# A change to a kernel

A Trainium2 kernel in raw Bass. Each change is traced through the code before it is run; then its result is given, and at the end why.

## The inputs

From the reference program:

~~~python
D_MODEL = 2048
BATCH = 1
SEQ = 256
DEPTH = 1
EPS = 1e-6
SSD_WIDTH = D_MODEL // 2
SSD_HEAD_DIM = 64
SSD_HEADS = SSD_WIDTH // SSD_HEAD_DIM
SSD_GROUPS = 2
SSD_STATE = 128
SSD_CONV = 4
SSD_CHUNK = 128
ATT_WIDTH = D_MODEL - SSD_WIDTH
ATT_HEAD_DIM = 128
ATT_HEADS = ATT_WIDTH // ATT_HEAD_DIM
ATT_KV_HEADS = 4
IDX_HEADS = 16
IDX_HEAD_DIM = 64
IDX_TOPK_MAX = 256
Q_BLOCK = 128
D_FF = 4 * D_MODEL
MIX_WIDTH = SSD_WIDTH + ATT_WIDTH
DT_COL_SCALE = 0.1
N_Z = SSD_WIDTH
N_BC = SSD_GROUPS * SSD_STATE
CONV_CH = SSD_WIDTH + 2 * N_BC
N_DT = SSD_HEADS
N_Q = ATT_HEADS * ATT_HEAD_DIM
N_KV = ATT_KV_HEADS * ATT_HEAD_DIM
N_QI = IDX_HEADS * IDX_HEAD_DIM
N_KI = IDX_HEAD_DIM
N_WI = IDX_HEADS
IN_SIZES = (N_Z, CONV_CH, N_DT, N_Q, N_KV, N_KV, N_QI, N_KI, N_WI)
IN_WIDTH = N_Z + CONV_CH + N_DT + N_Q + 2 * N_KV + N_QI + N_KI + N_WI
NSA_HEADS = 8
NSA_KV_GROUPS = 2
NSA_HPG = NSA_HEADS // NSA_KV_GROUPS
NSA_HEAD_DIM = 128
NSA_WIDTH = NSA_HEADS * NSA_HEAD_DIM
def setup_inputs(seed=0):
    out = dict(first_inputs(seed))
    for name, value in second_inputs(seed + 1).items():
        if name != "x":
            out[name + "_2"] = value
    return out
def setup_inputs(seed=0):
    import zlib
    import numpy as np
    out = dict(_drawn_inputs(seed))
    spreads = {}
    factors = {'conv_b': 6.872,
     'g_ssd': 4.369,
     'g_q': 8.0,
     'g_k': 8.0,
     'g_kidx': 4.367,
     'g_mlp': 3.142,
     'ln1_w_2': 8.0,
     'cmp_pe_k_2': 114.632,
     'cmp_pe_v_2': 145.752,
     'cmp_w1_k_2': 2.863,
     'cmp_w2_k_2': 3.009,
     'gdn_norm_w_2': 23.385,
     'ln2_w_2': 17.614,
     'ln_f_w_2': 21.956,
     'rel_table_2': 20.045}
    for name, (base, spread) in spreads.items():
        noise = np.random.default_rng([zlib.crc32(name.encode()), seed]).standard_normal(out[name].shape)
        drawn = base * np.exp(spread * noise) if base else spread * noise
        out[name] = jnp.asarray(drawn.astype(out[name].dtype))
    for name, factor in factors.items():
        out[name] = (out[name] * factor).astype(out[name].dtype)
    return out
~~~

## The kernel

This version passes the check below. Parts that the changes do not touch are left out, as marked.

~~~python
from contextlib import ExitStack
import numpy as np
import concourse.bass as bass
from concourse import mybir
F32 = mybir.dt.float32
F32R = mybir.dt.float32r
ALU = mybir.AluOpType
ACT = mybir.ActivationFunctionType
AX_X = mybir.AxisListType.X
P = 128
D = 2048
S = 256
KD = D // P
FF = 4 * D
EPS = 1e-6
NEG = -1e30
PICKED = -3e38
SSD_W, SSD_HEADS, SSD_GROUPS = 1024, 16, 2
# ... lines 19 to 21 left out
IDX_HEADS, IDX_DIM, TOPK = 16, 64, 64
# ... lines 23 to 29 left out
BLOCK = 512
# ... lines 31 to 34 left out
UNITS = 4
# ... lines 36 to 42 left out
def constants():
# ... lines 44 to 46 left out
    m = {
        "ident": r == c,
        "twice": (r % (2 * N_CMP) == c) & (r < 4 * N_CMP),
        "upto": r <= c,
        "upto64": (r <= c) & same,
        "ones64": same,
        "neg_after": np.where(r <= c, 0.0, NEG),
# ... lines 54 to 68 left out
def steps(*names):
    return {name: n + 1 for n, name in enumerate(names)}
DEC = dict(pe=steps("sums"), dve=steps("biased", "dt", "adt", "acum", "last", "rows"),
           act=steps("abs", "exp", "a", "ln", "grown", "grown2"))
# ... lines 73 to 81 stand in the diff
CMP = dict(pe=steps("turned", "out"), act=steps("rows", "gelu", "out"))
NSA = dict(pe=steps("logits", "turned", "turned_c", "out"),
           dve=steps("masked", "top", "inv", "gated", "normed", "copied_c", "lo"), act=steps("exp", "copied", "hi"))
def delta_steps():
    pe, dve, act = [], [], []
    for p in range(2):
        pe += [f"decay{p}", f"kk{p}", f"turn{p}"]
        dve += [f"neg{p}", f"kk{p}", f"e_in{p}", f"e{p}", f"qk{p}"]
        act += [f"exp{p}", f"grown{p}", f"d{p}"]
# ... lines 91 to 101 left out
    return dict(pe=steps(*pe), dve=steps(*dve), act=steps(*act))
DELTA = delta_steps()
# ... lines 104 to 133 left out
def rounds(n):
    for _ in range(n):
        yield
# ... lines 137 to 151 left out
def split(ap, n):
    return ap.rearrange("p (a b) -> p a b", a=n)
def wide(ap, n):
    return ap.unsqueeze(2).to_broadcast([ap.shape[0], ap.shape[1], n])
def over(ap, n):
    return ap.unsqueeze(1).to_broadcast([ap.shape[0], n, ap.shape[1]])
# ... lines 158 to 163 left out
    def add(name, first, n, in_turns=False):
# ... lines 165 to 216 left out
def build(nc, t_in, x_out, bias_rows, x_kept, decay_rows):
    with ExitStack() as ctx:
# ... lines 219 to 235 left out
        psum = [ctx.enter_context(nc.psum_tensor(f"bank{i}", [P, 512], F32)) for i in range(8)]
# ... lines 237 to 239 left out
        def mat(name):
            i = MATS.index(name)
            return mats[:, i * P:(i + 1) * P]
        vec_at, at = {}, 0
# ... lines 244 to 248 left out
        def places(at, *sizes):
            out = []
            for n in sizes:
                assert at + n <= ARENA
                out.append(arena[:, at:at + n])
                at += n
            return out, at
        (small, dt, adt, acum, tmp, ea, dstate), kept_1 = places(0, 66, 32, 32, 32, 32, 16, 16)
        (qiT, kiT, sq0, sq1, root_1, conv_acc_1, score0, score1, sel0, sel1, best, relu0, relu1, wi, pt0, pt1, st0,
         st1), at = places(kept_1, QI_T * S, 2 * S, 512, 512, 512, 512, P, S, P, S, 8, 512, 512, 32, 512, 512, 8, 8)
# ... lines 259 to 262 left out
        rel = arena[0:REL_BUCKETS + 1, hot_at + 2 * S:hot_at + 2 * S + NSA_HEADS]
        rows = arena[0:NSA_HEADS, X_AT - 2 * S:X_AT]
        qT, kT = arena[:, X_AT:X_AT + Q_T * S], arena[:, X_AT + Q_T * S:X_AT + (Q_T + K_T) * S]
        val = arena[:, X_AT + (Q_T + K_T) * S:ARENA]
# ... lines 267 to 278 stand in the diff
        (sqa, sqb, root_m, relu_a, relu_b, relu_c), at = places(0, 512, 512, S, 512, 512, 512)
        sq_m, relu_m = [sqa, sqb], [relu_a, relu_b, relu_c]
        sq_total, *sq_bufs = [arena[:, X_AT - 512 * n:X_AT - 512 * (n - 1)] for n in (1, 2, 3)]
        (bias, gdn_in0, gdn_z0, gab, gates, beta), keep2 = places(
# ... lines 283 to 285 left out
        bias3, gab3 = split(bias, NSA_HEADS), split(gab, 2)
        (w_cmp2, vsvw, sqc, sqd, root_2, conv_acc_2), shared_at = places(keep2, 4 * P, 1024, 512, 512, 512, 512)
        sq_2 = [sqc, sqd]
        blocks, _ = places(shared_at, CMP_BLOCK * 2 * N_CMP, CMP_BLOCK * 2 * N_CMP)
        (hid0, hid1, kcmpT, vcmp, pc0, pc1, cst, nst0, nst1), at = places(
# ... lines 291 to 296 left out
        (np0, np1, npt0, npt1), _ = places(shared_at, 512, 512, 640, 640)
# ... lines 298 to 306 left out
        (state, conv_acc_3, d_all), at = places(0, HALF_HEADS * P, 512, 512)
        assert at <= first_half_at
        (eg,), at = places(keep2, HALF_HEADS * S)
# ... lines 310 to 347 left out
        def block_of(c, n):
            return x_tok[c][:, BLOCK * n:BLOCK * (n + 1)]
# ... lines 350 to 361 left out
        decays_spread = [[sem(f"decays_spread{c}_{n}") for n in range(2)] for c in range(2)]
# ... lines 363 to 377 left out
        dec_pe, dec_dve, dec_act = sem("decay_sums"), sem("decay_vector"), sem("decay_scalar")
# ... lines 379 to 382 left out
        x_back, x_saved, cmp2_loaded, grid_loaded, out_written = (
            sem("x_back"), sem("x_saved"), sem("w_cmp2_loaded"), sem("bias_grid_loaded"), sem("out_written"))
        prep_pe, prep_dve, prep_act = sem("ssd_prep_pe"), sem("ssd_prep_dve"), sem("ssd_prep_act")
        out_pe, out_dve, out_act = [[sem(f"ssd_out{c}_{n}") for c in range(2)] for n in ("pe", "dve", "act")]
# ... lines 387 to 409 left out
        y_dve, y_act = sem("y_scaled_vector"), sem("y_scaled_scalar")
# ... lines 411 to 414 left out
        def _(e):
# ... lines 416 to 550 left out
            def ssd_decays():
                yield from rounds(8)
                e.wait_ge(dec_dve, DEC["dve"]["adt"])
# ... lines 554 to 556 left out
                e.matmul(psum[5][0:32, 256:256 + P], adt, mat("upto"), start=True, stop=True).then_inc(dec_pe, 1)
# ... lines 558 to 572 left out
            def attention(c):
                A = ATT
                yield from rounds(3 * c)
                for it, (qb, h0) in enumerate(att_batches[c::2]):
                    nk, nh = P * (qb + 1), 4 // (qb + 1)
                    bank = [psum[3 + 2 * c + (it + n) % 2] for n in range(3)]
                    if it == 0:
                        e.wait_ge(head_scaled, 7)
                        e.wait_ge(score_relu, 2 * QI_T)
                        e.wait_ge(dec_dve, DEC["dve"]["last"])
# ... lines 583 to 610 left out
            def ssd_prepare():
# ... lines 612 to 614 left out
                for n in range(4):
                    c, g = n // 2, n % 2
                    e.wait_ge(conv_silu_done, 4 * g + 4)
                    for j in range(4):
                        done = e.transpose(psum[3 + n][:, j * P:(j + 1) * P], tile(xbcT, 4 * g + j)[:, c * P:(c + 1) * P],
                                           mat("ident"))
                    done.then_inc(prep_pe, 1)
# ... lines 622 to 624 left out
                e.wait_ge(prep_dve, A["dve"]["xdt0"])
                for g in range(2):
                    done = e.transpose(psum[3][:, g * P:(g + 1) * P], tile(xbcT, 8 + g)[:, 0:P], mat("ident"))
                done.then_inc(prep_pe, 1)
                e.wait_ge(prep_dve, A["dve"]["xdt1"])
# ... lines 630 to 634 left out
                done.then_inc(prep_pe, 1)
                yield
                e.wait_ge(prep_dve, A["dve"]["xdt3"])
                e.wait_ge(prep_act, A["act"]["b"])
                for g in range(2):
                    e.matmul(psum[5 + g][:, :], b_tok[:, g * P:(g + 1) * P], xds[:, 512 * g:512 * g + 512], start=True,
                             stop=True).then_inc(prep_pe, 1)
                    yield
            def ssd_output(c):
                A = OUT[c]
# ... lines 645 to 651 stand in the diff
                        e.wait_ge(out_dve[c], n_dve * (q4 - 1) + A["dve"]["y"])
                    e.wait_ge(out_dve[c], n_dve * q4 + A["dve"]["scaled"])
                    for j in range(2):
                        ch = 2 * q4 + j
                        out = y_bank[:, j * 2 * P:(j + 1) * 2 * P]
                        done = e.matmul(out, xdt[c][:, ch * P:(ch + 1) * P], dec[c][q4 % 2][:, j * 2 * P:(j + 1) * 2 * P], start=True,
                                        stop=c == 0)
                        if c == 1:
                            done = e.matmul(out, state_T[:, ch * P:(ch + 1) * P], c_dec[:, j * 2 * P:(j + 1) * 2 * P],
# ... lines 661 to 663 left out
            def ssd_gate():
                A = GATE["act"]
                yield from rounds(3)
                for g in range(2):
                    for j in range(2):
                        e.wait_ge(gate_act, A[f"sq{g}{j}"])
                        e.matmul(psum[6 + g][:, 0:S], ones[:, :], ysq[g][j][:, 0:S], start=j == 0, stop=False)
                        done = e.matmul(psum[6 + g][:, 0:S], ones[:, :], ysq[g][j][:, S:2 * S], start=False, stop=j == 1)
# ... lines 672 to 779 left out
            def gdn_decays():
                e.wait_ge(gdec_dve, DEC["dve"]["adt"])
                e.matmul(psum[6][:, 0:16], mat("upto64"), graw, start=True, stop=True)
                e.matmul(psum[6][:, 16:32], mat("ones64"), graw, start=True, stop=True).then_inc(gdec_pe, 1)
# ... lines 784 to 1042 left out
        def _(e):
            unit = use = made = 0
            def split_to(n):
                nonlocal made
                while made < min(n, UNIT_AT["end"]):
                    p, half = unit_of[made]
                    i = made % UNITS
                    e.wait_ge(unit_hi, made + 1)
                    if made // 2 == UNIT_AT["gab"] // 2:
                        hi, w = split(w_hi[:, i, :], UNIT_K), ring[:, p % PIECES, half * UNIT:(half + 1) * UNIT]
                        e.tensor_tensor(hi[:, :, 64:104], split(w, UNIT_K)[:, :, 0:40], hi[:, :, 0:40].bitcast(F32),
                                        ALU.subtract).then_inc(unit_lo, 1)
                        made += 1
                        continue
                    e.tensor_tensor(w_lo[:, i, :], ring[:, p % PIECES, half * UNIT:(half + 1) * UNIT],
                                    w_hi[:, i, :].bitcast(F32), ALU.subtract).then_inc(unit_lo, 1)
                    made += 1
# ... lines 1060 to 1119 left out
            def gained(t, gain, dst):
                nonlocal n_xg
                e.wait_ge(xg_hi, n_xg + 1)
                e.scalar_tensor_tensor(out=tile(dst[:, 1, :], t), in0=tile(xT, t), scalar=vec(gain, t),
                                       in1=tile(dst[:, 0, :], t).bitcast(F32), op0=ALU.mult,
                                       op1=ALU.subtract).then_inc(xg_lo, 1)
# ... lines 1126 to 1183 left out
            def scoring():
# ... lines 1185 to 1201 left out
                for qb in range(2):
                    n = qb * P
                    e.wait_ge(score_added, 4 * QI_T)
                    e.tensor_tensor(score[qb][:, n:n + P], score[qb][:, n:n + P], mat("neg_before"),
# ... lines 1206 to 1218 left out
                    e.tensor_tensor(sel_neg[qb][:, n:n + P], sel_neg[qb][:, n:n + P], mat("neg_before"),
# ... lines 1220 to 1222 left out
            def ssd_decays():
                V, A = DEC["dve"], DEC["act"]
                e.tensor_tensor(split(dt, 2), dtwi[:, :, 0:16], over(vec("dt_bias", 0, 16), 2), ALU.add).then_inc(dec_dve, 1)
                yield from rounds(3)
                e.wait_ge(dec_act, A["ln"])
                e.scalar_tensor_tensor(out=dt, in0=dt, scalar=0.0, in1=tmp, op0=ALU.max, op1=ALU.add).then_inc(dec_dve, 1)
                e.wait_ge(dec_dve, V["dt"])
                e.wait_ge(dec_act, A["a"])
                e.scalar_tensor_tensor(out=split(adt, 2), in0=split(dt, 2), scalar=-1.0, in1=over(ea, 2), op0=ALU.mult,
# ... lines 1232 to 1240 stand in the diff
                V, A = ATT["dve"], ATT["act"]
                pr, st = relu_buf[c], (st0, st1)[c]
                yield from rounds(3 * c + 1)
                e.wait_ge(score_added, 4 * QI_T)
                for it, (qb, h0) in enumerate(att_batches[c::2]):
# ... lines 1246 to 1248 left out
                    if it == 0:
                        e.wait_ge(select_steps, 2 + 2 * (3 + 2 * (TOPK // 8)))
                    e.wait_ge(att_pe[c], 3 * it + ATT["pe"]["logits"])
                    e.scalar_tensor_tensor(out=split(pr, nh), in0=split(bank[0][:, :], nh), scalar=SCALE,
# ... lines 1253 to 1265 stand in the diff
                    e.tensor_tensor(dst[1], split(bank[2][:, 0:nh * P], nh), dst[0].bitcast(F32),
                                    ALU.subtract).then_inc(att_dve[c], 1)
                    yield
            def gained_residual(gain, dst):
# ... lines 1270 to 1306 left out
            def ssd_prepare():
# ... lines 1308 to 1310 left out
                e.wait_ge(dec_act, DEC["act"]["grown"])
                for n in range(4):
                    c, g = n // 2, n % 2
                    dst = xdt[c][:, 512 * g:512 * g + 512]
                    e.wait_ge(prep_pe, n + 1)
                    e.wait_ge(dec_dve, DEC["dve"]["dt"])
                    e.tensor_tensor(split(dst, 8), split(psum[3 + n][:, :], 8),
                                    wide(dt[:, 16 * c + 8 * g:16 * c + 8 * g + 8], 64), ALU.mult).then_inc(prep_dve, 1)
                    if c == 0:
                        e.wait_ge(prep_dve, PREP["dve"][f"xdt{n}"])
# ... lines 1321 to 1327 stand in the diff
                yield from rounds(c)
# ... lines 1329 to 1349 stand in the diff
                        for half in range(2):
                            p = slice(64 * half, 64 * half + 64)
                            xs_ = tile(xbcT, ch)[p, c * P:(c + 1) * P]
                            done = e.scalar_tensor_tensor(out=xs_, in0=xs_, scalar=vec("d_skip", ch)[p, :],
# ... lines 1354 to 1360 stand in the diff
                    e.wait_ge(out_dve[c], 4 * len(OUT[c]["dve"]))
                for g in range(2):
                    for j in range(2):
                        n = 2 * g + j
# ... lines 1365 to 1369 left out
                for g in range(2):
                    root = gate_root[:, g * S:(g + 1) * S]
# ... lines 1372 to 1379 left out
                    for j in range(2):
                        n = 2 * g + j
                        e.wait_ge(gate_act, A[f"hi{g}{j}"])
                        e.tensor_tensor(pair(mix_lo, n), pair(zT, n), pair(mix_hi, n).bitcast(F32),
                                        ALU.subtract).then_inc(gate_dve, 1)
# ... lines 1385 to 1393 left out
            def relu_scaled(t):
                nonlocal n_up, use
                buf = relu_m[n_up % 3]
                add_half(tile(buf, t % 2), psum[use % 3], bank_read[use % 3])
                if t % 2:
# ... lines 1399 to 1404 stand in the diff
                    e.scalar_tensor_tensor(out=split(buf, 2), in0=split(buf, 2), scalar=0.0, in1=over(root_m, 2), op0=ALU.max,
                                           op1=ALU.mult).then_inc(up_scaled, 1)
                    n_up += 1
                use += 1
            def squared_lo(n, hid):
                e.wait_ge(up_hi, n + 1)
                e.tensor_tensor(pair(hid[:, 1, :], n % 8), relu_m[n % 3], pair(hid[:, 0, :], n % 8).bitcast(F32),
                                ALU.subtract).then_inc(up_lo, 1)
            def up_tiles(first, hid):
                nonlocal unit
                for t in range(first, KD):
                    for i in range(2):
                        split_to(unit + UNITS)
# ... lines 1418 to 1425 left out
            def down_blocks(f):
                nonlocal unit
                for n in range(D // BLOCK):
                    b = f * (D // BLOCK) + n
                    for i in range(8):
                        split_to(unit + UNITS)
                        unit += 1
                        if f == FF // D - 1 and n > 0 and i == 4:
                            e.wait_ge(ln_loaded, 16)
                            e.wait_ge(tok_squared, 2 * n)
                            for c in range(2):
                                e.tensor_tensor(block_of(c, n - 1), block_of(c, n - 1),
                                                ln_rows[:, BLOCK * (n - 1):BLOCK * n], ALU.mult).then_inc(tok_gained, 1)
# ... lines 1439 to 1447 left out
            def mlp(hid, evacuate=None):
                nonlocal unit
                for f in range(FF // D):
# ... lines 1451 to 1458 left out
                    else:
                        drain(project(16, 2, residual if f < FF // D - 1 else evacuate))
# ... lines 1461 to 1464 left out
            def compress_blocks(m):
# ... lines 1466 to 1475 left out
                e.tensor_tensor(blocks_r[m][:, :, 2 * N_CMP:], split(blocks[m], CMP_BLOCK),
                                blocks_r[m][:, :, 0:2 * N_CMP].bitcast(F32), ALU.subtract).then_inc(blk_lo, 1)
# ... lines 1478 to 1486 left out
            def gdn_decays_2():
                V, A = DEC["dve"], DEC["act"]
# ... lines 1489 to 1497 left out
            def gdn_decays_3():
                V, A = DEC["dve"], DEC["act"]
                e.wait_ge(gdec_pe, 1)
                e.tensor_copy(gcum, psum[6][:, 0:16]).then_inc(gdec_dve, 1)
                e.wait_ge(gdec_dve, V["acum"])
                e.tensor_tensor(glast, psum[6][:, 16:32], gcum, ALU.subtract).then_inc(gdec_dve, 1)
# ... lines 1504 to 1578 left out
            def nsa(c):
                V, A, W = NSA["dve"], NSA["act"], NSA["pe"]
# ... lines 1581 to 1664 left out
            def delta_rule(half, c):
                V, A, W = DELTA["dve"], DELTA["act"], DELTA["pe"]
# ... lines 1667 to 1755 left out
            def delta_out(half, c):
                wide = tail_bufs[c][1]
# ... lines 1758 to 1802 left out
        def _(e):
            unit = use = made = 0
            def split_to(n):
                nonlocal made
                while made < min(n, UNIT_AT["end"]):
                    p, half = unit_of[made]
                    i = made % UNITS
                    if made >= 2:
                        e.wait_ge(piece_loaded[p % PIECES], 16 * (p // PIECES + 1))
                    if made >= UNITS:
                        e.wait_ge(unit_used, made - UNITS + 1)
                    e.copy(w_hi[:, i, :], ring[:, p % PIECES, half * UNIT:(half + 1) * UNIT]).then_inc(unit_hi, 1)
                    made += 1
# ... lines 1816 to 1897 left out
            for t in range(KD):
                if t % 4 == 0:
                    e.wait_ge(x_loaded[t // 4], 16)
                e.activation(tile(mix_hi, t), tile(xT, t), ACT.Copy, scale=vec("g_mix", t)).then_inc(xg_hi, 1)
# ... lines 1902 to 1922 left out
            def head_norms():
                yield from rounds(1)
                e.wait_ge(head_summed, 1)
                e.activation(root_1[:, 0:S], psum[6][:, 0:S], ACT.Sqrt, bias=eps[:, 0:1],
                             scale=1.0 / IDX_DIM).then_inc(head_root, 1)
                for s in range(1, 7):
# ... lines 1929 to 1937 left out
                    e.activation(root_1, psum[6][:, :], ACT.Sqrt, bias=eps[:, 0:1], scale=1.0 / P).then_inc(head_root, 1)
# ... lines 1939 to 1941 left out
            def bias_table():
                yield from rounds(3)
                e.wait_ge(rows_summed, 1)
                e.copy(rows, psum[7][0:NSA_HEADS, :]).then_inc(rows_copied, 1)
            def scoring():
                yield from rounds(3)
                for n in range(2 * QI_T):
# ... lines 1949 to 1952 left out
                    e.activation(split(relu_buf[n % 2], 2)[:, :, 0:nk], split(psum[3 + n % 2][:, :], 2)[:, :, 0:nk], ACT.Relu,
                                 scale=float(IDX_DIM) ** -0.5).then_inc(score_relu, 1)
                    yield
            def ssd_decays():
                A, V = DEC["act"], DEC["dve"]
                e.wait_ge(dec_dve, V["biased"])
                e.activation(tmp, dt, ACT.Abs).then_inc(dec_act, 1)
                e.wait_ge(dec_act, A["abs"])
                e.activation(tmp, tmp, ACT.Exp, scale=-1.0).then_inc(dec_act, 1)
                e.activation(ea, vec("a_log", 0, 16), ACT.Exp).then_inc(dec_act, 1)
                e.wait_ge(dec_act, A["exp"])
                e.activation(tmp, tmp, ACT.Ln, bias=ones[:, 0:1]).then_inc(dec_act, 1)
# ... lines 1965 to 1967 left out
            def attention(c):
                A, V, W = ATT["act"], ATT["dve"], ATT["pe"]
                pr, pt, st = relu_buf[c], (pt0, pt1)[c], (st0, st1)[c]
                for it, (qb, h0) in enumerate(att_batches[c::2]):
# ... lines 1972 to 1975 left out
                    if it == 0 and c == 0:
                        e.wait_ge(dec_dve, DEC["dve"]["last"])
                        e.activation(dstate, dstate, ACT.Exp).then_inc(dec_act, 1)
                    for j in range(nh):
                        done = e.activation(pr[:, j * nk:(j + 1) * nk], pr[:, j * nk:(j + 1) * nk], ACT.Exp,
                                            bias=st[:, j:j + 1], scale=1.0, accum_out=st[:, 4 + j:5 + j])
                    done.then_inc(att_act[c], 1)
                    yield from rounds(3)
                    e.wait_ge(att_pe[c], 3 * it + W["turned"])
                    e.copy(pt, bank[1][:, :]).then_inc(att_act[c], 1)
                    yield from rounds(2)
                    dst = split(mix_hi[:, (8 + h0) * S:(8 + h0 + nh) * S], nh)[:, :, qb * P:(qb + 1) * P]
                    e.wait_ge(att_pe[c], 3 * it + W["out"])
                    e.copy(dst, split(bank[2][:, 0:nh * P], nh)).then_inc(att_act[c], 1)
            n_z_done = 0
            def z_half_tanh(stage, z, j, at_use):
# ... lines 1992 to 1997 left out
                e.activation(z_bufs[stage][j % 2], tile(z, j), ACT.Tanh, scale=0.5).then_inc(z_tanh, 1)
                n_z_done += 1
            def conv_stage(stage, dst, z, n_z):
                nonlocal unit, use
                for t in range(12 + n_z):
                    for i in range(2):
                        split_to(unit + UNITS)
# ... lines 2005 to 2017 left out
            def ssd_prepare():
                W = PREP["pe"]
                for c in range(2):
                    e.wait_ge(att_dve[c], 15)
                    e.wait_ge(att_pe[c], 9)
# ... lines 2023 to 2033 stand in the diff
                    e.dma_start(dec[c][0], rows_of(c, 0)).then_inc(decays_spread[c][0], 16)
                for g in range(2):
                    e.wait_ge(prep_pe, W[f"state{g}"])
# ... lines 2037 to 2046 stand in the diff
                        e.dma_start(dec[c][(q4 + 1) % 2], rows_of(c, q4 + 1)).then_inc(decays_spread[c][(q4 + 1) % 2], 16)
# ... lines 2048 to 2057 stand in the diff
                for g in range(2):
                    for j in range(2):
                        e.wait_ge(gate_dve, V[f"zy{g}{j}"])
                        e.activation(ysq[g][j], pair(zT, 2 * g + j), ACT.Square).then_inc(gate_act, 1)
                    yield
                yield
                for g in range(2):
                    e.wait_ge(gate_pe, g + 1)
                    e.activation(gate_root[:, g * S:(g + 1) * S], psum[6 + g][:, 0:S], ACT.Sqrt, bias=eps[:, 0:1],
                                 scale=1.0 / (SSD_W // SSD_GROUPS)).then_inc(gate_act, 1)
                    for j in range(2):
                        e.wait_ge(gate_dve, V[f"g{g}{j}"])
                        e.copy(pair(mix_hi, 2 * g + j), pair(zT, 2 * g + j)).then_inc(gate_act, 1)
# ... lines 2071 to 2077 left out
            def up_tile(t, hid):
                nonlocal n_up, use
                buf = relu_m[n_up % 3]
                if n_up >= 3:
                    e.wait_ge(up_lo, n_up - 2)
                lift(tile(buf, t % 2))
# ... lines 2084 to 2089 stand in the diff
                    e.activation(buf, buf, ACT.Square).then_inc(up_squared, 1)
                    e.wait_ge(up_squared, n_up + 1)
                    e.copy(pair(hid[:, 0, :], n_up % 8), buf).then_inc(up_hi, 1)
                    n_up += 1
            def up_tiles(first, hid):
                nonlocal unit
                for t in range(first, KD):
                    for i in range(2):
                        split_to(unit + UNITS)
# ... lines 2099 to 2102 left out
            def turned_copies():
                yield
                for b in range(8):
# ... lines 2106 to 2108 left out
                    e.copy(block_of(c, n), psum[3 + b % 4][:, :]).then_inc(tok_copied, 1)
            def squares(n):
                for c in range(2):
                    e.wait_ge(down_added, 2 * (FF // D - 1) * (D // BLOCK) + 2 * n + c + 1)
                    e.activation(tok_sq[c], block_of(c, n), ACT.Square,
# ... lines 2114 to 2141 left out
            def gate_tanhs():
                e.wait_ge(small_copied, 3)
                e.activation(split(gates, 2), gab3[:, :, 0:24], ACT.Tanh, scale=0.5).then_inc(gate_tanh, 1)
                e.activation(split(beta, 2), gab3[:, :, 32:40], ACT.Tanh, scale=0.5).then_inc(gate_tanh, 1)
            def blocks_hi(m):
                e.wait_ge(blk_added, m + 1)
                e.copy(blocks_r[m][:, :, 0:2 * N_CMP], split(blocks[m], CMP_BLOCK)).then_inc(blk_hi, 1)
            def compress_rows(m):
                e.wait_ge(unit_used, unit)
                e.copy(hid_rows[m], psum[3][0:4 * N_CMP, 0:CMP_HID]).then_inc(cmp_act, 1)
# ... lines 2152 to 2154 left out
            def compress_out(m):
                e.wait_ge(cmp_pe, 2 * m + CMP["pe"]["out"])
                if m == 0:
                    e.copy(kcmpT, psum[5][:, 0:2 * N_CMP]).then_inc(cmp_act, 1)
                else:
                    e.wait_ge(pads_cleared, 1)
                    e.copy(vcmp[0:N_CMP, :], psum[5][0:N_CMP, 0:2 * P]).then_inc(cmp_act, 1)
            def gdn_decays_1():
                A, V = DEC["act"], DEC["dve"]
# ... lines 2164 to 2166 left out
                e.activation(gtmp, gtmp, ACT.Exp, scale=-1.0).then_inc(gdec_act, 1)
                e.activation(ea2, vec("a_log2", 0, 8), ACT.Exp).then_inc(gdec_act, 1)
                e.wait_ge(gdec_act, A["exp"])
                e.activation(gtmp, gtmp, ACT.Ln, bias=ones[:, 0:1]).then_inc(gdec_act, 1)
            def gdn_decays_2():
                V = DEC["dve"]
                e.wait_ge(gdec_dve, V["last"])
                e.activation(kd_scale, glast, ACT.Exp).then_inc(gdec_act, 1)
                e.activation(k_scale, gcum, ACT.Exp).then_inc(gdec_act, 1)
# ... lines 2176 to 2215 left out
            for c in range(2):
                e.wait_ge(unit_used, unit)
                e.copy(vsvw[:, c * 512:(c + 1) * 512], psum[use % 3][:, :]).then_inc(bank_read[use % 3], 1)
# ... lines 2219 to 2222 left out
            def compressed():
                base = 2 + 2 * (3 + 2 * (TOPK // 8))
                for qb in range(2):
                    e.wait_ge(select_steps, base + 9 * qb + 5)
                    e.activation(p_cmp[qb], p_cmp[qb], ACT.Exp).then_inc(pc_exp, 1)
                    yield
            def nsa(c):
                V, W = NSA["dve"], NSA["pe"]
# ... lines 2231 to 2299 left out
            def vector_norms(half):
                for n in range(4):
# ... lines 2302 to 2305 left out
                    e.activation(vec_sq[1 if half else m][c],
                                 gdn_in[half][:, 1024 * m + 512 * c:1024 * m + 512 * c + 512], ACT.Square,
                                 scale=1.0 if m else P * EPS ** 0.5).then_inc(vec_squared, 1)
# ... lines 2309 to 2311 left out
                if half:
                    e.wait_ge(gdec_act, DEC["act"]["grown"])
                    e.copy(of_half(q_sum, 1), of_half(psum[7][:, 0:16], 1)).then_inc(q_summed, 1)
                else:
                    e.wait_ge(gdec_dve, DEC["dve"]["dt"])
                e.activation(of_half(k_root, half), of_half(psum[7][:, 16:32], half), ACT.Sqrt, bias=eps[:, 0:1],
                             scale=1.0).then_inc(k_rooted, 1)
# ... lines 2319 to 2325 left out
            def delta_rule(half, c):
                V, A, W = DELTA["dve"], DELTA["act"], DELTA["pe"]
# ... lines 2328 to 2333 left out
                for p in range(2):
                    tok = slice(p * P, (p + 1) * P)
                    e.wait_ge(delta_dve[c], b + V[f"neg{p}"])
                    e.activation(dec_t, dec_t, ACT.Exp).then_inc(delta_act[c], 1)
                    e.activation(split(eg_c, 2)[:, :, tok], split(bank_a[:, 0:256], 2), ACT.Exp).then_inc(delta_act[c], 1)
                    yield from rounds(2)
                    e.wait_ge(delta_pe[c], b_pe + W[f"turn{p}"])
                    e.copy(d_, bank_a[:, 0:256]).then_inc(delta_act[c], 1)
                    for level in LEVELS:
                        yield
                        e.wait_ge(delta_pe[c], b_pe + W[f"x{p}_{level}"])
                        if level == LEVELS[0]:
                            e.copy(xs, bank_b[:, 0:256]).then_inc(delta_act[c], 1)
                        else:
                            e.copy(xe, bank_b[:, :]).then_inc(delta_act[c], 1)
                        yield
                    yield
                    e.wait_ge(delta_pe[c], b_pe + W[f"uw{p}"])
# ... lines 2352 to 2359 left out
                    e.activation(w_t[p], bank_a[:, 256:512], ACT.Copy, scale=-1.0).then_inc(delta_act[c], 1)
                    yield
                o3 = split(nv_, 2)
                for ch in range(S // CHUNK):
                    if ch:
                        yield
                    if ch % 2:
                        p = ch // 2
                        e.wait_ge(delta_pe[c], b_pe + W[f"o{p}"])
                        e.copy(o3[:, :, p * P:(p + 1) * P], split(bank_a[:, 0:256], 2)).then_inc(delta_act[c], 1)
                    yield
            def delta_out(half, c):
                sq, wide = tail_bufs[c]
# ... lines 2373 to 2378 left out
                e.activation(wide, tail_bank(half, c), ACT.Sqrt, bias=eps[:, 1:2], scale=1.0 / P).then_inc(tail_act[c], 1)
# ... lines 2380 to 2384 left out
                e.copy(mix2_hi[:, at:at + 2 * S], wide).then_inc(tail_act[c], 1)
# ... lines 2386 to 2394 left out
            squares(D // BLOCK - 1)
            for c in range(2):
                e.wait_ge(tok_summed, c + 1)
                e.activation(tok_sum[:, c:c + 1], tok_sum[:, c:c + 1], ACT.Sqrt, bias=eps[:, 0:1],
                             scale=1.0 / D).then_inc(tok_root, 1)
            for c in range(2):
                e.wait_ge(tok_rstd, c + 1)
# ... lines 2402 to 2407 stand in the diff
            e.memset(ones[:, :], 1.0).then_inc(ones_set, 1)
            e.memset(eps[:, 1:2], EPS * P * EPS).then_inc(ones_set, 1)
            e.memset(eps[:, 0:1], EPS).then_inc(ones_set, 1)
# ... lines 2411 to 2450 left out
            e.wait_ge(dec_dve, DEC["dve"]["rows"])
# ... lines 2452 to 2488 left out
        def _(e):
# ... lines 2490 to 2500 left out
            for n, piece in enumerate(order):
                if n < 2:
                    continue
# ... lines 2504 to 2513 stand in the diff
def columns(w, k_tiles=KD):
    n = w.shape[1] // P
    return np.ascontiguousarray(w.reshape(k_tiles, P, n, P).transpose(2, 1, 0, 3)).reshape(n, P, -1)
# ... lines 2517 to 2528 left out
def kernel(**inputs):
# ... lines 2530 to 2535 left out
    at, cut = 0, {}
# ... lines 2537 to 2540 left out
    at = 0
# ... lines 2542 to 2608 left out
    x_out = nc.dram_tensor("x_out", (P, KD * S), _mybir.dt.float32, kind="ExternalOutput").ap()
# ... lines 2610 to 2616 left out
~~~

## The check

Each version is built for the chip and then run in the instruction-level simulator with its race detector on. The run must end, and the outputs must be finite and agree with the reference within bounds. A version can fail by a data race, a semaphore race, a deadlock, NaN or inf, wrong values, a read of memory that it has not written, or a refusal by the build. The simulator fills memory that was never written with NaN and refuses most reads of bytes that still belong to an earlier tile.

## Change 1, to the kernel above

~~~diff
--- before.py
+++ after.py
@@ -73,9 +73,9 @@
 ATT = dict(pe=steps("logits", "turned", "out"), dve=steps("masked", "top", "inv", "normed", "lo"),
            act=steps("exp", "copied", "hi"))
 PREP = dict(pe=steps("x0", "x1", "x2", "x3", "b", "cb", "state0", "state1"),
-            dve=steps("xdt0", "xds0", "xdt1", "xds1", "xdt2", "xdt3"), act=steps("b", "cb", "state0", "state1"))
-OUT = [dict(pe=steps("out"), dve=steps("sub", "neg", "scaled", "y"), act=steps("exp")),
-       dict(pe=steps("out"), dve=steps("sub", "neg", "c", "scaled", "y"), act=steps("grown", "exp"))]
+            dve=steps("xdt0", "xds0", "xdt1", "xds1", "xdt2", "xdt3", "cb"), act=steps("b", "state0", "state1"))
+OUT = [dict(pe=steps("out"), dve=steps("scaled", "y"), act=steps("exp")),
+       dict(pe=steps("out"), dve=steps("c", "scaled", "y"), act=steps("grown", "exp"))]
 GATE = dict(dve=steps("zy00", "zy01", "zy10", "zy11", "inv0", "g00", "g01", "lo00", "lo01", "inv1", "g10", "g11", "lo10",
                       "lo11"),
             act=steps("sq00", "sq01", "sq10", "sq11", "root0", "hi00", "hi01", "root1", "hi10", "hi11"))
@@ -267,12 +267,14 @@
         xbcT = arena[:, X_AT - XBC_T * S:X_AT]
         zT = arena[:, X_AT - (XBC_T + Z_T) * S:X_AT - XBC_T * S]
         dtwi = split(small, 2)
-        (state_T, xdt0, xdt1, xds, b_tok, cb00, cb01, cb10, cb11, dec0, dec1, c_dec, ysq0, ysq1, gate_root), at = places(
-            kept_1, 1024, 1024, 1024, 1024, 2 * P, P, P, P, P, 512, 512, 512, 512, 512, 512)
+        (state_T, xdt0, xdt1, xds, b_tok, cb_all, dec0, dec1, c_dec, ysq0, ysq1, gate_root), at = places(
+            kept_1, 1024, 1024, 1024, 1024, 2 * P, 4 * P, 512, 512, 512, 512, 512, 512)
         (acum_rows,), at = places(at, P)
         assert at <= X_AT - (XBC_T + Z_T) * S - 2 * S - NSA_HEADS
-        xdt, cbT, ysq = [xdt0, xdt1], [[cb00, cb01], [cb10, cb11]], [[ysq0, ysq1], [dec0, dec1]]
+        xdt, ysq = [xdt0, xdt1], [[ysq0, ysq1], [dec0, dec1]]
         dec = [[dec0, xds[:, 0:512]], [dec1, xds[:, 512:1024]]]
+        def cbT(g, c):
+            return cb_all[:, (2 * g + c) * P:(2 * g + c + 1) * P]
         def rows_of(c, q4):
             return bass.AP(tensor=decay_rows.tensor, offset=(16 * c + 4 * q4) * P, ap=[[0, P], [1, 4 * P]])
         att_batches = [(0, 0), (0, 4), (1, 0), (1, 2), (1, 4), (1, 6)]
@@ -645,7 +647,8 @@
                 n_dve = len(A["dve"])
                 y_bank = psum[4 + 2 * c]
                 yield from rounds(c + 1)
-                e.wait_ge(prep_act, PREP["act"]["state1" if c else "cb"])
+                if c:
+                    e.wait_ge(prep_act, PREP["act"]["state1"])
                 for q4 in range(4):
                     yield from rounds(2)
                     if q4 > 0:
@@ -1232,9 +1235,9 @@
                                        op1=ALU.mult).then_inc(dec_dve, 1)
                 yield from rounds(4)
                 e.wait_ge(dec_pe, 1)
-                e.tensor_copy(acum, psum[5][:, 0:32]).then_inc(dec_dve, 1)
+                e.tensor_scalar(acum, psum[5][:, 0:32], -1.0, None, ALU.mult).then_inc(dec_dve, 1)
                 e.wait_ge(dec_dve, V["acum"])
-                e.tensor_tensor(dstate, psum[5][:, 32:48], acum[:, 0:16], ALU.subtract).then_inc(dec_dve, 1)
+                e.tensor_tensor(dstate, psum[5][:, 32:48], acum[:, 0:16], ALU.add).then_inc(dec_dve, 1)
                 e.tensor_copy(acum_rows[0:32, :], psum[5][0:32, 256:256 + P]).then_inc(dec_dve, 1)
             drain(projections_1(), small_to_tokens(), head_norms(), scoring(), one_after_another(rounds(2), ssd_decays()))
             def attention(c):
@@ -1253,13 +1256,12 @@
                                            in1=over(sel_neg[qb], nh), op0=ALU.mult, op1=ALU.add).then_inc(att_dve[c], 1)
                     e.wait_ge(att_dve[c], b + V["masked"])
                     e.tensor_reduce(st[:, 0:nh], split(pr, nh), AX_X, ALU.max, negate=True).then_inc(att_dve[c], 1)
-                    yield
                     e.wait_ge(att_act[c], 3 * it + A["exp"])
                     e.reciprocal(st[:, 4:4 + nh], st[:, 4:4 + nh]).then_inc(att_dve[c], 1)
                     e.wait_ge(att_dve[c], b + V["inv"])
                     e.tensor_tensor(split(pr, nh), split(pr, nh), wide(st[:, 4:4 + nh], nk),
                                     ALU.mult).then_inc(att_dve[c], 1)
-                    yield from rounds(4)
+                    yield from rounds(5)
                     dst = [split(part[:, (8 + h0) * S:(8 + h0 + nh) * S], nh)[:, :, qb * P:(qb + 1) * P]
                            for part in (mix_hi, mix_lo)]
                     e.wait_ge(att_act[c], 3 * it + A["hi"])
@@ -1321,7 +1323,11 @@
                         e.tensor_tensor(split(xds[:, 512 * g:512 * g + 512], 8), split(dst, 8),
                                         wide(dstate[:, 8 * g:8 * g + 8], 64), ALU.mult).then_inc(prep_dve, 1)
                     yield
-                yield from rounds(5)
+                yield from rounds(4)
+                e.wait_ge(prep_pe, PREP["pe"]["cb"])
+                e.tensor_tensor(split(cb_all, 4), split(psum[4][:, :], 4), over(mat("upto"), 4),
+                                ALU.mult).then_inc(prep_dve, 1)
+                yield
             def ssd_output(c):
                 V, A = OUT[c]["dve"], OUT[c]["act"]
                 y_bank = psum[4 + 2 * c]
@@ -1329,21 +1335,15 @@
                 for q4 in range(4):
                     d = dec[c][q4 % 2]
                     g, b, b_act = q4 // 2, len(V) * q4, len(A) * q4
-                    e.wait_ge(decays_spread[c][q4 % 2], 16 * (q4 // 2 + 1))
                     if c == 1:
                         e.wait_ge(out_act[c], b_act + A["grown"])
-                    e.tensor_tensor(split(d, 4), split(d, 4),
-                                    wide(acum[:, 16 * c + 4 * q4:16 * c + 4 * q4 + 4], P),
-                                    ALU.subtract).then_inc(out_dve[c], 1)
-                    e.wait_ge(out_dve[c], b + V["sub"])
-                    e.tensor_tensor(split(d, 4), split(d, 4), over(mat("neg_after"), 4), ALU.add).then_inc(out_dve[c], 1)
-                    if c == 1:
                         e.tensor_tensor(split(c_dec, 4), split(c_dec, 4), over(tile(xbcT, 10 + g)[:, P:2 * P], 4),
                                         ALU.mult).then_inc(out_dve[c], 1)
                     e.wait_ge(out_act[c], b_act + A["exp"])
-                    e.wait_ge(prep_act, PREP["act"]["cb"])
-                    e.tensor_tensor(split(d, 4), split(d, 4), over(cbT[g][c], 4), ALU.mult).then_inc(out_dve[c], 1)
-                    yield from rounds(2)
+                    e.wait_ge(prep_dve, PREP["dve"]["cb"])
+                    e.scalar_tensor_tensor(out=split(d, 4), in0=split(d, 4), scalar=1.0, in1=over(cbT(g, c), 4),
+                                           op0=ALU.min, op1=ALU.mult).then_inc(out_dve[c], 1)
+                    yield from rounds(3)
                     e.wait_ge(out_pe[c], q4 + 1)
                     for j in range(2):
                         ch = 2 * q4 + j
@@ -1354,7 +1354,7 @@
                                                           in1=y_bank[p, (2 * j + half) * P:(2 * j + half + 1) * P],
                                                           op0=ALU.mult, op1=ALU.add)
                     done.then_inc(out_dve[c], 1)
-                    yield from rounds(2)
+                    yield
             def ssd_gate():
                 V, A = GATE["dve"], GATE["act"]
                 for c in range(2):
@@ -1399,6 +1399,7 @@
                     bank_done(e, use - 1)
                     bank_done(e, use)
                     if n_up % 32 == 0:
+                        split_to(unit + UNITS)
                         e.wait_ge(norm_root, 2 + 2 * (n_up // 32))
                         e.reciprocal(root_m, root_m).then_inc(norm_rstd, 1)
                         e.wait_ge(norm_rstd, 2 + 2 * (n_up // 32))
@@ -2023,11 +2024,6 @@
                 yield from rounds(8)
                 e.wait_ge(prep_pe, W["b"])
                 e.copy(b_tok, psum[3][:, 0:2 * P]).then_inc(prep_act, 1)
-                e.wait_ge(prep_pe, W["cb"])
-                for g in range(2):
-                    for c in range(2):
-                        done = e.copy(cbT[g][c], psum[4][:, (2 * g + c) * P:(2 * g + c + 1) * P])
-                done.then_inc(prep_act, 1)
                 yield
                 for c in range(2):
                     e.wait_ge(decays_kept, 16)
@@ -2037,10 +2033,10 @@
                     e.copy(state_T[:, 512 * g:512 * g + 512], psum[5 + g][:, :]).then_inc(prep_act, 1)
                     yield
             def ssd_output(c):
-                V = OUT[c]["dve"]
                 yield from rounds(c)
+                e.wait_ge(dec_dve, DEC["dve"]["acum"])
                 for q4 in range(4):
-                    b, d = len(V) * q4, dec[c][q4 % 2]
+                    d = dec[c][q4 % 2]
                     if q4 < 3:
                         if q4 > 0:
                             e.wait_ge(out_pe[c], q4)
@@ -2048,10 +2044,15 @@
                     if c == 1:
                         if q4 > 0:
                             e.wait_ge(out_pe[c], q4)
-                        e.wait_ge(decays_spread[c][q4 % 2], 16 * (q4 // 2 + 1))
+                    e.wait_ge(decays_spread[c][q4 % 2], 16 * (q4 // 2 + 1))
+                    if c == 1:
                         e.activation(c_dec, d, ACT.Exp).then_inc(out_act[c], 1)
-                    e.wait_ge(out_dve[c], b + V["neg"])
-                    e.activation(d, d, ACT.Exp).then_inc(out_act[c], 1)
+                        e.wait_ge(out_act[c], 2 * q4 + OUT[c]["act"]["grown"])
+                    for j in range(4):
+                        h = 16 * c + 4 * q4 + j
+                        done = e.activation(d[:, j * P:(j + 1) * P], d[:, j * P:(j + 1) * P], ACT.Exp,
+                                            bias=acum[:, h:h + 1])
+                    done.then_inc(out_act[c], 1)
                     yield from rounds(4)
             def ssd_gate():
                 A, V = GATE["act"], GATE["dve"]
@@ -2084,6 +2085,7 @@
                 use += 1
                 if t % 2:
                     if n_up % 32 == 0:
+                        split_to(unit + UNITS)
                         e.wait_ge(norm_summed, 2 + 2 * (n_up // 32))
                         e.activation(root_m, psum[7][:, 0:S], ACT.Sqrt, bias=eps[:, 0:1], scale=1.0 / D).then_inc(norm_root, 1)
                     e.wait_ge(up_scaled, n_up + 1)
@@ -2402,6 +2404,9 @@
                 e.wait_ge(tok_gained, 6)
                 for n in range(2):
                     e.activation(block_of(c, n), block_of(c, n), ACT.Copy, scale=tok_sum[:, c:c + 1]).then_inc(y_act, 1)
+            for scaled, count, n in ((y_act, 3, 0), (y_dve, 3, 3), (y_act, 4, 1), (y_dve, 4, 2)):
+                e.wait_ge(scaled, count)
+                e.dma_start(x_out[:, D + BLOCK * n:D + BLOCK * (n + 1)], block_of(1, n)).then_inc(out_written, 16)
             assert unit == made == UNIT_AT["end"] and use == USE["end"]
         @block.gpsimd
         def _(e):
@@ -2504,10 +2509,9 @@
                 if n >= PIECES:
                     e.wait_ge(unit_lo, split_end[n - PIECES])
                 e.dma_start(ring[:, n % PIECES, :], piece).then_inc(piece_loaded[n % PIECES], 16)
-            for c in range(2):
-                for made, count, n in ((y_act, 1, 0), (y_dve, 1, 3), (y_act, 2, 1), (y_dve, 2, 2)):
-                    e.wait_ge(made, 2 * c + count)
-                    e.dma_start(x_out[:, D * c + BLOCK * n:D * c + BLOCK * (n + 1)], block_of(c, n)).then_inc(out_written, 16)
+            for made, count, n in ((y_act, 1, 0), (y_dve, 1, 3), (y_act, 2, 1), (y_dve, 2, 2)):
+                e.wait_ge(made, count)
+                e.dma_start(x_out[:, BLOCK * n:BLOCK * (n + 1)], block_of(0, n)).then_inc(out_written, 16)
             e.wait_ge(out_written, 128)
             e.wait_ge(rows_written, 16)
             e.wait_ge(x_saved, 16)
~~~

### Trace

1. Hunks in order.
- Step tables: `PREP` moves "cb" from act to dve; `OUT` drops "sub" and "neg".
- Places: four P-wide cb buffers become `cb_all` of 4*P, with `cbT(g, c)` as a function.
- PE `ssd_output`: the prep_act wait stays only for c=1.
- DVE decays: `acum` is stored negated; `dstate` uses add.
- DVE attention: one yield moves from before the reciprocal to after the normalising.
- DVE `ssd_prepare`: masked evacuation of psum[4] into `cb_all`.
- DVE `ssd_output`: sub and neg go; min/mult replaces mult; yields become 3+1.
- DVE `relu_scaled` and ACT `up_tile`: an extra `split_to`.
- ACT `ssd_prepare`: the cb copy goes. ACT `ssd_output`: four biased exps.
- Output DMAs for c=1 move to the ACT queue.

2. Tables. PREP dve is now xdt0=1, xds0=2, xdt1=3, xds1=4, xdt2=5, xdt3=6, cb=7. The DVE loop increments in that order (xds only for c==0), then cb gives 7. PREP act is b=1, state0=2, state1=3; ACT increments once at `e.copy(b_tok, ...)` and once per g, total 3. The PE wait on `state1` is 3, which is reached. OUT[0] dve has 2 steps, OUT[1] has 3; PE uses `n_dve = len(A["dve"])` and the gate uses `4 * len(OUT[c]["dve"])`, 8 and 12. Increments: c=0 has scaled, y = 2 per q4; c=1 has c, scaled, y = 3. They agree.

3. Space: 4*P replaces P+P+P+P at the same place, so `dec0` and everything after keep their addresses. Index `(2 * g + c) * P` matches the removed copy's source `(2 * g + c) * P`.

4. Does PE c=0 overwrite psum[4] before DVE has read cb there? PE waits `n_dve * q4 + A["dve"]["scaled"]` = 1 at q4=0. DVE issues that increment only after `e.wait_ge(prep_dve, PREP["dve"]["cb"])`, value 7, so the psum[4] read is complete. For c=1, y_bank is psum[6], read last by state1, and that wait remains. The same chain covers `cb_all` as an operand.

5. The new cb instruction: one PSUM input, one SBUF input broadcast to [P,4,P], SBUF output. One PSUM tensor input is legal for VectorE. It waits prep_pe cb (6), after the matmuls into psum[4]. Meanwhile ACT reads psum[3], another bank, and state matmuls use 5 and 6. No collision. Can DVE hang there? PE's cb needs xdt1, issued by DVE earlier. The state matmuls, which need ACT's b, come after cb, and ACT's b needs only prep_pe b. The exact PE lines at 630-634 are left out, but the cb step has no printed dependence on later DVE work.

6. The sign of `acum`. DVE writes -acum. `dstate` = last + (-acum), as before. The exp bias is `acum[:, h:h + 1]` with h = 16c+4q4+j: h=0 first, 21 at c=1, q4=1, j=1, and 31 last, within 32 columns. The row DMA takes `acum_rows`, copied straight from psum[5], still unnegated. So exp(row_t - acum_s), the old expression. `c_dec` = exp(row) is unaffected. Printed code shows no other reader of `acum`; omitted lines cannot be checked.

7. The mask. Old: `neg_after` adds NEG where r > c, so exp gives 0. New: `upto` (r <= c) zeroes cb in those places. There the exponent is acum_t - acum_s with s > t, which is positive since adt = -dt*exp(a_log). Over 128 tokens it may pass 88 and exp may be inf. Then inf * 0 would be NaN. The new instruction has `scalar=1.0, op0=ALU.min` first: min(inf, 1) = 1, times 0 = 0. In the kept triangle the exponent is at most 0 apart from rounding, so min does nothing. Products are finite. The intermediate inf in `d` remains until DVE overwrites it in place before PE reads it; whether it occurs depends on unprinted inputs. The check speaks of finite outputs.

8. ACT `ssd_output`, c=1. q4=0: DMA to dec[1][1], wait decays_spread[1][0] >= 16, c_dec exp gives out_act 1; wait 2*0+1 = 1, so the read of d is complete before the in-place exp; the last of four gives 2. DVE waits b_act+2 = 2. q4=1: out_pe >= 1 before the DMA into dec[1][0]; wait [1] >= 16; values 3 and 4. q4=3: no DMA, wait [1] >= 32, values 7 and 8. For c=0: 1 to 4. The four column slices are disjoint, with the increment on the last; ScalarE is strict FIFO per the Trainium skill's tensor-engine page, and attention's exps use the same form. The bias read is covered by `e.wait_ge(dec_dve, DEC["dve"]["acum"])`.

9. Did DVE lose a needed DMA wait? Its `decays_spread` wait went, but it reads d only after out_act exp, which follows ACT's wait on the full 16 or 32. The next DMA into the same slot is issued after out_pe, which follows DVE scaled. Each DMA's count was waited for before the following one is issued, so no two share the semaphore in flight.

10. c_dec on DVE: waits grown, multiplies, increments c. PE waits 3*q4+2, which includes c. ACT overwrites c_dec only after out_pe >= q4. y reads the bank after `out_pe[c] >= q4 + 1`; PE's next write waits y. The later round of y (3 instead of 2) leaves the period at 4, and PE needs it only at the next q4.

11. Attention yields: 1+4 become 0+5, period kept at 6 with the final yield. DVE now blocks on ACT's exp in the same round as top. ACT's exp needs only top of that c; lines 1972-1975 are left out. Work ahead of it on ACT, c=0's `copied` in c=1's exp round, needs PE turned, hence c=0 normed, which DVE now issues even earlier. Unit splitting has four units of slack. No cycle appears.

12. `split_to(unit + UNITS)` inside the helpers: `unit` is only read, so the closure works. ACT's hi of unit+3 waits unit_used >= unit, meaning PE has used what this tile pair consumed, already needed for the bank evacuation. DVE's matching lo waits unit_hi, which ACT issues before its own norm_summed wait. Values of n_up are 0 and 32 only. A ring reload needs older unit_lo, already issued. No cycle.

13. Outputs. y_act is 1, 2 for c=0 and 3, 4 for c=1; likewise y_dve. ACT waits 3,3,4,4 for blocks 0,3,1,2, and sync waits 1,1,2,2. Offsets D + 512n complete the 4096 columns. Eight DMAs give 128. The loop stands outside `for c`, after all y_act increments on ACT; DVE's y_dve does not depend on these DMAs. The name `scaled` leaves ACT's `made` intact for the assert.

14. Weighing: no certain fault. The riskiest new access is the exp of the unmasked triangle, closed by `op0=ALU.min` before the mult; next is PE's dropped cb wait, closed by the DVE wait on `PREP["dve"]["cb"]`. Residual risk lies in an intermediate inf being objected to, and in omitted round offsets. The version is expected to pass.

Verdict before the run: it passes the check (chance of passing: 82 in 100).

### Result

The version produced NaN or inf.

~~~text
NonfiniteError: dt.float32@arena_set+3682:[[18128, 128], [1, 128]]_acted has 497 nonfinite elements, 3.033447265625%
~~~

## Trying a fix

Step 7 found it, and wrongly let it pass. Offset 3682 is 384 past `xds` at 3298: slice j=3 of `dec[0][1]`, so head 7 or 15. `_acted` names the activation's own result; 497 of 16384 elements, 3.033%, are nonfinite before `ALU.min` can act.

~~~diff
--- before.py
+++ after.py
@@ -75,6 +75,6 @@
 PREP = dict(pe=steps("x0", "x1", "x2", "x3", "b", "cb", "state0", "state1"),
             dve=steps("xdt0", "xds0", "xdt1", "xds1", "xdt2", "xdt3", "cb"), act=steps("b", "state0", "state1"))
-OUT = [dict(pe=steps("out"), dve=steps("scaled", "y"), act=steps("exp")),
-       dict(pe=steps("out"), dve=steps("c", "scaled", "y"), act=steps("grown", "exp"))]
+OUT = [dict(pe=steps("out"), dve=steps("neg", "scaled", "y"), act=steps("exp")),
+       dict(pe=steps("out"), dve=steps("neg", "c", "scaled", "y"), act=steps("grown", "exp"))]
 GATE = dict(dve=steps("zy00", "zy01", "zy10", "zy11", "inv0", "g00", "g01", "lo00", "lo01", "inv1", "g10", "g11", "lo10",
                       "lo11"),
@@ -1338,4 +1338,7 @@
                     if c == 1:
                         e.wait_ge(out_act[c], b_act + A["grown"])
+                    e.wait_ge(decays_spread[c][q4 % 2], 16 * (q4 // 2 + 1))
+                    e.tensor_tensor(split(d, 4), split(d, 4), over(mat("neg_after"), 4), ALU.add).then_inc(out_dve[c], 1)
+                    if c == 1:
                         e.tensor_tensor(split(c_dec, 4), split(c_dec, 4), over(tile(xbcT, 10 + g)[:, P:2 * P], 4),
                                         ALU.mult).then_inc(out_dve[c], 1)
@@ -2049,4 +2052,5 @@
                         e.activation(c_dec, d, ACT.Exp).then_inc(out_act[c], 1)
                         e.wait_ge(out_act[c], 2 * q4 + OUT[c]["act"]["grown"])
+                    e.wait_ge(out_dve[c], len(OUT[c]["dve"]) * q4 + OUT[c]["dve"]["neg"])
                     for j in range(4):
                         h = 16 * c + 4 * q4 + j
~~~

Adding `neg_after` before the biased exponentials drives every excluded exponent to about -1e30, so the activation yields 0 there; kept entries gain 0 and stay unchanged. The vector engine writes `d` only after the DMA and, for c=1, after `grown`. Counts per q4 become 3 and 4, which the waits take from the tables. The added handshake matches the passing kernel's, so a new cycle looks unlikely; a fault hidden later in the change is the main risk. Chance of passing: 86 in 100.

The patched version passed the check.

The run confirms that adding `neg_after` before the exp suffices; the patched version was not run on a chip. The patch cures the fault: no exponent in `d` is left that can overflow. It gives back one of the two dropped vector operations, the vector engine's `decays_spread` wait before it and the exp's wait on it. Apart from rounding on the diagonal, `ALU.min` is now redundant, and so is the `upto` factor in `cb_all`, as is the scalar engine's `decays_spread` wait for c=0. No other place needs mending.

## Why change 1 failed

The rule, that the exp itself must not write a nonfinite value, comes from the message, which names an activation's result and not an output of the kernel; the check also lists "NaN or inf" as a failure by itself. Before the change, NEG held the excluded exponents far below zero. By the code's arithmetic min(inf, 1) times 0 is 0, so in that reading only the checker objects; no chip run shows how VectorE's min treats inf.

The trace in hindsight. Step 7 went wrong at its close. It let the inf go with "The check speaks of finite outputs", although the check's "NaN or inf" is not limited to outputs. That the size depends on unprinted inputs is true, but it gives no bound: the exponent is a sum of up to 127 terms of dt*exp(a_log) on the forbidden side, and the removed `over(mat("neg_after"), 4)` was the only printed bound on it before the exp.

Step 6 called the new exponent "the old expression". That is right for the sign and the subtraction; for r > c the old exp's input also carried NEG, which step 7 took up. Step 14 called the exp of the unmasked triangle "closed by `op0=ALU.min` before the mult", which is false, since the min runs after the exp has written its inf. It named the inf as a residual risk, and the verdict still gave 82.

Step 5 on the `cb_all` instruction, step 6 on the sign of `acum` and step 13 on the outputs hold: the patched version keeps those edits and redraws the `OUT` counts and the waits around the exp.

To carry over. When a mask moves from before an exp to after it, bound the exponent in the masked-out half, and treat an inf written by the exp as a failure under a check that watches intermediates, even if a later min or a zero removes it.
